# A change to a kernel

A Trainium2 kernel in raw Bass. Each change is traced through the code before it is run; then its result is given, and at the end why.

## The inputs

From the reference program:

~~~python
D_MODEL = 1024
BATCH = 1
SEQ = 512
DEPTH = 2
GRID_W = 64
CTX_LEN = 256
N_MIXERS = 2
N_FNET_LAYERS = (DEPTH + 1) // 2
N_RWKV_LAYERS = DEPTH // 2
N_VRES_LAYERS = N_RWKV_LAYERS - 1
FNET_GROUPS = 4
FNET_GROUP_DIM = D_MODEL // FNET_GROUPS
HEAD_SIZE = 64
N_HEADS = D_MODEL // HEAD_SIZE
D_DECAY_LORA = 64
D_AAA_LORA = 64
D_MV_LORA = 32
D_GATE_LORA = 128
N_DIRS = 2
N_EXPERTS = 16
D_EXPERT = 1024
CAPACITY_FACTOR = 2
NORM_EPS = 1e-6
LNX_EPS = 64e-5
HEAD_DIM = 64
N_GROUP_HEADS = 4
GROUP_WIDTH = N_GROUP_HEADS * HEAD_DIM
MIX_WIDTH = 4 * GROUP_WIDTH
MLA_Q_RANK = 256
MLA_KV_RANK = 128
MLA_NOPE = 64
MLA_ROPE = 32
MLA_V = 64
SWA_KV_HEADS = 2
SWA_WINDOW = 128
IDX_HEADS = 8
IDX_DIM = 32
DSA_TOPK = 256
FOX_HEADS = 4
D_FF = 4 * D_MODEL
ROPE_THETA = 10000.0
Q_BLOCK = 128
EPS = 1e-6
IN_WIDTH = sum(IN_SPLITS)
_drawn_inputs = setup_inputs
def setup_inputs(seed=0):
    out = dict(first_inputs(seed))
    for name, value in second_inputs(seed + 1).items():
        if name != "x":
            out[name + "_2"] = value
    return out
def setup_inputs(seed=0):
    import zlib
    import numpy as np
    out = dict(_drawn_inputs(seed))
    spreads = {}
    factors = {'ada_b': 3.033,
     'fnet_bo': 7.535,
     'rw_w1': 3.38,
     'rw_w2': 3.361,
     'rw_lnx_b': 8.0,
     'mla_q_norm_2': 8.0,
     'mla_kv_norm_2': 5.794,
     'swa_sinks_2': 8.0,
     'fox_b_f_2': 3.88}
    for name, (base, spread) in spreads.items():
        noise = np.random.default_rng([zlib.crc32(name.encode()), seed]).standard_normal(out[name].shape)
        drawn = base * np.exp(spread * noise) if base else spread * noise
        out[name] = __import__('jax').numpy.asarray(drawn.astype(out[name].dtype))
    for name, factor in factors.items():
        out[name] = (out[name] * factor).astype(out[name].dtype)
    return out
~~~

## The kernel

This version passes the check below. Parts that the changes do not touch are left out, as marked.

~~~python
import concourse.bass as bass
from concourse import mybir
from contextlib import ExitStack, contextmanager
import math
import numpy as np
D = 1024
KT = D // 128
NX, NC = 512, 256
NE = 16
CAPX, CAPC = 2 * NX // NE, 2 * NC // NE
FILL = CAPX + CAPC
HALF = 512
# ... lines 13 to 19 left out
HEADS = 4
# ... lines 21 to 167 left out
AT_BANK, AT_FREE = {}, {}
# ... lines 169 to 182 left out
class Steps:
    def __init__(self, order):
        self.order, self.last = order, 0
    def next(self, *name):
        at = place_in(self.order, name)
        n, self.last = at - self.last, at
# ... lines 189 to 194 left out
    def rest(self):
        n, self.last = len(self.order) - self.last, 0
# ... lines 197 to 201 left out
    def at(self, more=0):
        v = self.n + more
        for i, per in self.loops:
            v = i * per + v
        return v
# ... lines 207 to 239 left out
class Side:
    def __init__(self, eng, K):
        self.eng, self.K = eng, K
        self.t = {k: Tally() for k in ("slab", "filled", "fed", "asked", "answered", "nd", "na", "np", "more")}
        self.bank, self.width = 0, 8
        self.doubled = False
    def add(self, name):
        self.t[name].n += 1
        return 1
# ... lines 249 to 254 left out
    def reuses(self):
        return self.bank >= self.width
    def reused(self):
        return self.t["filled"].at(1 - self.width)
    def next_bank(self):
        self.bank += 1
        return self.K.banks[(self.bank - 1) % self.width]
# ... lines 262 to 273 left out
        at = self.slot()
# ... lines 275 to 278 left out
        first = {k: t.n for k, t in self.t.items()}
# ... lines 280 to 290 left out
def build(nc, slabs_d, vecs_d, tabs1_d, tabs2_d, aux_d, lora_d, x_d, ctx_d, out_d, kv_d):
# ... lines 292 to 296 left out
    with stack:
        def sb(name, shape):
            return stack.enter_context(nc.sbuf_tensor(name, shape, f32))
        def sem(name):
            return stack.enter_context(nc.semaphore(name))
        ring = [sb(f"ring{s}", [128, KT, HALF]) for s in range(RING)]
        resx, resc = sb("resx", [128, KT, NX]), sb("resc", [128, KT, NC])
        hx, hc = sb("hx", [128, KT, NX]), sb("hc", [128, KT, NC])
# ... lines 305 to 310 left out
        P = [stack.enter_context(nc.psum_tensor(f"bank{i}", [128, 512], f32)) for i in range(8)]
        slab_loaded = [sem(f"slab_loaded{s}") for s in range(2 * RING)]
        at_pe, at_dve, at_act, pe_steps = (sem(n) for n in ("at_pe", "at_dve", "at_act", "pe_steps"))
        rk_pe, rk_dve, rk_act, rk_pool = (sem(n) for n in ("rk_pe", "rk_dve", "rk_act", "rk_pool"))
# ... lines 315 to 320 stand in the diff
        tok_filled, tok_drained, rows_stored = (sem(n) for n in ("tok_filled", "tok_drained", "rows_stored"))
        index_summed, index_ready, gathered, pool_steps = (sem(n) for n in ("index_summed", "index_ready", "gathered", "pool_steps"))
        slab_used, filled, drained, fed, mix_used = (sem(n) for n in ("slab_used", "filled", "drained", "fed", "mix_used"))
        asked, answered, tables_loaded, aux_loaded, stored = (sem(n) for n in ("asked", "answered", "tables_loaded", "aux_loaded", "stored"))
# ... lines 325 to 341 left out
        ident, ones, headones = tab("ident"), tab("ones"), tab("headones")
# ... lines 343 to 350 left out
        segx = (resx, hx, NX, 0)
        segc = (resc, hc, NC, 1)
        sqx, sqc = cut(work, 0, KT, NX), cut(work, KT * NX, KT, NC)
        rstd = cut(work, KT * (NX + NC), NX + NC)
        sqx0, sqc0 = cut(work, 8192, KT, NX), cut(work, 8192 + KT * NX, KT, NC)
        sqx3 = cut(work, 8192, KT, NX)
# ... lines 357 to 375 left out
        FN_TILES = [(hx, 0, 128, AE, 0), (hx, 128, 128, AE, 1), (hx, 257, 128, AO, 0), (hx, 385, 127, AO, 1),
# ... lines 377 to 410 left out
        Rx, o = cut(work, 0, KT + 2, NX), (KT + 1) * NX
# ... lines 412 to 499 left out
        of, rows_b = o2, {}
# ... lines 501 to 503 left out
        sum_down = [cut(work, of + 1024 * i, 8, 128) for i in range(4)]
# ... lines 505 to 519 left out
        def down_weights(w):
            w = w[:, :, :].rearrange("p a b -> p (a b)").rearrange("p (a b) -> p a b", a=16)
            return {f"a{i + 1}{k + 1}": w[:, k:16:2, 128 * i:128 * i + 128] for i in range(2) for k in range(2)}
        sq2 = cut(work, o2, KT, NX)
# ... lines 524 to 541 left out
        lows, sums, esink = ([cut(hcf, o + at + HEADS * j, HEADS) for j in range(2)] for at in (0, 8, 16))
        rstd2 = PT[:, 0, :]
        OT = hx
# ... lines 545 to 567 left out
        def ex_count(order, l, i, name, first=0):
# ... lines 569 to 595 left out
        def _(sp):
# ... lines 597 to 605 left out
            def single(first, last, apart):
                for n in range(first, last):
                    sp.wait_ge(slab_used, n + 1 - apart)
                    load(n + RING)
            def experts(l, first, apart):
                ahead = RING if l == 0 else 2 * RING
                others = {1: ("act", "g0"), 3: ("dve", "hid0"), 5: ("act", "g1"), 7: ("dve", "hid1"), 10: ("dve", "ys0"), 11: ("dve", "ys1")}
                def pair(i, last=False):
                    by_pe = 0
                    for q in range(12):
# ... lines 616 to 627 left out
                        elif not last or q < 9:
# ... lines 629 to 679 left out
        def _(pe):
            me = Side(pe, K)
            t = me.t
            def mm(out, lhsT, rhs, k, n):
                return pe.matmul(out, lhsT, rhs, start=(k == 0), stop=(k == n - 1))
            def square_sum(k, parts):
                pe.wait_ge(norm_act, me.next("na"))
                for sq, b, n in parts:
# ... lines 688 to 693 stand in the diff
                pe.wait_ge(norm_act, me.t["na"].at(k + 1 - KT))
            def transposed(parts):
                if me.reuses():
                    pe.wait_ge(drained, me.reused())
                b = me.next_bank()
                for in_, rows, at in parts:
                    m = pe.transpose(b[0:in_.shape[1], at:at + rows], in_, ident[0:rows, 0:rows])
                m.then_inc(filled, me.add("filled"))
            def dense(segs, first=None, then=None):
                pe.wait_ge(slab_loaded[me.slot()], me.landed())
                w = me.next_slab()
                for j in range(4):
                    for h, n in segs:
                        if me.reuses():
                            pe.wait_ge(drained, me.reused())
                        b = me.next_bank()
                        for k in range(KT):
                            if first and j == 0:
                                first(k)
                            m = mm(b[:, 0:n], w[:, k, j * 128:(j + 1) * 128], h[:, k, :], k, KT)
                        m.then_inc(filled, me.add("filled"))
# ... lines 715 to 727 stand in the diff
            def ada_slab(n):
                pe.wait_ge(slab_loaded[me.slot()], me.landed())
                w = me.next_slab()
# ... lines 731 to 752 left out
            for k in range(KT):
                square_sum(k, [(sqx0, P[6], NX), (sqc0, P[7], NC)])
            me.t["na"].n += 1 + KT
            me.t["nd"].n += KT
            with me.loop("ada", ADA_SLABS // RING - 1):
                for n in range(RING):
                    pe.wait_ge(drained, me.t["filled"].at(1 - RING))
                    ada_slab(n)
            pe.wait_ge(fed, me.next("fed"))
            pe.wait_ge(drained, me.first_bank())
# ... lines 763 to 767 left out
            pe.wait_ge(drained, me.first_bank())
# ... lines 769 to 774 left out
            for pair in range(2):
                for i, (src, at, n, part, _) in enumerate(FN_TILES):
                    if me.reuses():
                        pe.wait_ge(drained, me.reused())
# ... lines 779 to 790 left out
            pe.wait_ge(drained, me.first_bank())
# ... lines 792 to 798 left out
            for g in range(4):
                for part in range(2):
                    if me.reuses():
                        pe.wait_ge(drained, me.reused())
# ... lines 803 to 809 left out
            pe.wait_ge(drained, me.reused())
            even(me.next_bank(), lambda a: a.rearrange("p (g f) -> p g f", g=4)[:, :, 128])
            pe.wait_ge(fed, me.next("fed"))
            pe.wait_ge(drained, me.first_bank())
            me.width = 6
            me.t["slab"].n += 2
            for f in range(KT):
                if f % 4 == 0:
                    pe.wait_ge(norm_pool, 3 + f // 4)
                for part in range(2):
                    if me.reuses():
                        pe.wait_ge(drained, me.reused())
# ... lines 822 to 824 left out
                        m = mm(b[:, 0:n], wsum[part][:, 4 * (f // 4) + g, 128 * (f % 4):128 * (f % 4) + 128], (FE, FO)[part][:, g, :], g, 5 - part)
                        if f == 4 and part == 1 and g == 0:
                            m.then_inc(slab_used, 3)
# ... lines 828 to 836 stand in the diff
                W = NX + NC * ctx
                me.t["nd"].n += 2 * KT
                me.t["na"].n += 1 + KT
                pe.wait_ge(drained, me.first_bank())
# ... lines 841 to 843 left out
                def htile(k, tt):
                    return hx[:, k, tt * 128:(tt + 1) * 128] if tt < 4 else hc[:, k, (tt - 4) * 128:(tt - 3) * 128]
                for k in range(KT):
                    shifted(k)
                    m = mm(P[0][0:NE, :], router[:, l, k, :], hx[:, k, :], k, KT)
# ... lines 849 to 861 left out
                for tt in range(tiles):
# ... lines 863 to 874 left out
                for j in range(4, 2 * tiles):
# ... lines 876 to 885 left out
                pe.wait_ge(tok_drained, 12 * l + 2 * tiles)
                pe.wait_ge(drained, me.first_bank())
# ... lines 888 to 901 left out
                with me.loop("expert_ctx" if ctx else "expert", NE // 2) as i:
# ... lines 903 to 935 left out
                    def turned(h):
# ... lines 937 to 1065 left out
            def banks(p, *name, after=()):
# ... lines 1067 to 1069 left out
                for engine in ("dve", "act", "pool"):
                    order = {"dve": RK_DVE, "act": RK_ACT, "pool": RK_POOL}[engine]
                    last = max(((-step[1], place_in(order, step[2:])) for step in list(after) + freed if step[0] == engine), default=None)
                    if last:
                        pe.wait_ge(*rk_done(engine, p + last[0], *order[last[1] - 1]))
# ... lines 1075 to 1160 left out
            def other_term(outs, d, b, q, part):
                c = GC * b + q
                if part == 0:
                    return heads2(outs[0][:, q * CH:(q + 1) * CH], BK[d][:, c, CH:128], Vt[:, c, :], first=q == 0, last=False, across=True)
                return heads2(outs[1][:, q * CH:(q + 1) * CH], Vt[:, c, :], QK[d][:, c - GC, :], first=q == 0, last=False, across=True)
# ... lines 1166 to 1180 left out
            def chunk_sums(p, d, b, beside=None):
# ... lines 1182 to 1185 left out
                for q, c in enumerate(chunks(b)):
                    m = heads2(outs[0][:, q * CH:(q + 1) * CH], BK[d][:, c, 0:CH], WU[:, c, CH:128], first=False, last=q == GC - 1)
# ... lines 1188 to 1190 left out
                if b:
                    for q, c in enumerate(chunks(b)):
                        m = heads2(outs[1][:, q * CH:(q + 1) * CH], WU[:, c, CH:128], QB[d][:, c - GC, :], first=False, last=q == GC - 1)
# ... lines 1194 to 1206 left out
            for p in range(KT):
                for d in range(2):
# ... lines 1209 to 1217 left out
                    for l in range(1, 6):
# ... lines 1219 to 1223 left out
                        if (d, l) == (1, 1):
                            head_sums(p, "var", sqs, "act", ("sq",))
# ... lines 1226 to 1249 left out
                chain(KT, 1, j)
            head_sums(KT, "mean", Y, "dve", ("yf", 1))
            head_sums(KT, "var", sqs, "act", ("sq",))
# ... lines 1253 to 1259 stand in the diff
                    square_sum(k, [(sq2, b, NX)])
                me.t["na"].n += 1
                me.t["nd"].n += KT
            me.t["na"].n -= 1
            def at_ready(l, *name, after=()):
                for engine, order in (("dve", AT_DVE), ("act", AT_ACT)):
                    last = max((place_in(order, step[1:]) for step in list(after) + AT_FREE.get(name, []) if step[0] == engine), default=0)
                    if last:
                        pe.wait_ge(*at_done(engine, l, *order[last - 1]))
# ... lines 1269 to 1273 left out
            with me.loop("layer", 2) as l:
                ak = Steps(AT_PE)
                def product(name, w, c0):
                    out = at_ready(l, "x", name)
                    for k in range(KT):
                        m = mm(out[:, :], w[:, k, c0:c0 + 128], hx[:, k, :], k, KT)
                    m.then_inc(at_pe, ak.one("x", name))
                def by_token(out, w, c0, n, tt):
                    for k in range(KT):
                        m = mm(out, hx[:, k, tt * 128:(tt + 1) * 128], w[:, k, c0:c0 + n], k, KT)
# ... lines 1284 to 1326 left out
                def turned(u, h):
# ... lines 1328 to 1342 left out
                def turned_rows(u):
                    out = at_ready(l, "OT", u, after=[("dve", "ev", u)])
                    for j in range(2):
                        m = pe.transpose(out[:, j * 128:(j + 1) * 128], rowsO[:, j * 128:(j + 1) * 128], ident)
                    m.then_inc(at_pe, ak.one("OT", u))
                me.t["na"].n += 1
                me.t["nd"].n += KT
                pe.wait_ge(drained, me.first_bank())
# ... lines 1351 to 1374 left out
                for j, tiles in enumerate(((0, 1), (2,))):
                    out = at_ready(l, "ss", j, after=[("act", "x", "ackv")])
                    for k, f in enumerate(tiles):
                        m = mm(out[:, :], ones, S[:, f, :], k, len(tiles))
# ... lines 1379 to 1434 left out
                for u in range(len(ATTENTION)):
                    more = u + 1 < len(ATTENTION)
                    turned(u, 0)
                    turned(u, 1)
# ... lines 1439 to 1443 left out
                    turned(u, 2)
                    times_values(u, 1)
                    turned(u, 3)
# ... lines 1447 to 1449 left out
                    times_values(u, 3).then_inc(at_pe, ak.one("A", u))
                turned_rows(len(ATTENTION) - 1)
# ... lines 1452 to 1462 stand in the diff
                            if each:
                                each(k)
                            m = mm(ff_result(n, name), left[:, k, :], right[:, k, :], k, count)
                            if name == "p3" and k == 0 and last:
                                m.then_inc(slab_used, 1)
                        return m
                    def summed(step):
                        pe.wait_ge(ff_pool, l * (4 * FF) + (4 * n + step))
                        if turned:
                            pe.wait_ge(ff_turned, l * 4 + step)
                    if n >= 2:
                        pe.wait_ge(ff_drained, l * FF + (n - 1))
                    term("p1", a["a11"], b["b11"], ready and ready(0))
                    term("p2", a["a12"], b["b21"], ready and ready(1))
                    summed(1)
                    if made is not None:
                        pe.wait_ge(ff_made, made)
# ... lines 1480 to 1487 stand in the diff
                        pe.wait_ge(ff_turned, l * 4 + 4)
                    if n >= 1:
                        pe.wait_ge(ff_act, l * (2 * FF) + 2 * n)
                    term("p4", a["a22"], b["t4"])
                    pe.wait_ge(ff_pool, l * (4 * FF) + (4 * n + 4))
                    term("p3", sums[3], b["b22"]).then_inc(ff_pe, 1)
                def input_ready(half):
                    return lambda k: scaled(4 * half + k)
                for c in range(2):
                    for sl in range(4):
                        pe.wait_ge(slab_loaded[me.slot()], me.landed())
                        w = me.next_slab()
                        for q in range(2):
                            first = (c, sl, q) == (0, 0, 0)
                            block_of(12 * c + 2 * sl + q, up_weights(w, q), [z[q] for z in sum_up], h_b,
                                     ready=input_ready if first else None, turned=first, last=q == 1)
                    for j in range(4):
                        pe.wait_ge(slab_loaded[me.slot()], me.landed())
# ... lines 1506 to 1518 stand in the diff
            me = Side(act, K)
            t = me.t
            def tile_square(k, segs, wait=True):
                if wait:
                    act.wait_ge(norm_dve, me.next("nd"))
                for res, sq in segs:
                    m = act.activation(sq[:, k, :], res[:, k, :], ACT.Square)
                m.then_inc(norm_act, me.add("na"))
            def tile_squares(segs, wait=True):
                for k in range(KT):
                    tile_square(k, segs, wait)
            def root(root, parts):
                act.wait_ge(norm_pe, me.next("np"))
                at = 0
                for b, n in parts:
                    act.activation(root[:, at:at + n], b[:, 0:n], ACT.Ln, bias=tiny, scale=1.0 / D)
                    at += n
                act.drain()
                act.activation(root[:, 0:at], root[:, 0:at], ACT.Exp, scale=-0.5).then_inc(norm_act, me.add("na"))
            def shifts(segs, l, which):
                for k in range(KT):
                    act.wait_ge(norm_dve, me.next("nd"))
                    for h, j in segs:
                        m = act.activation(h[:, k, :], h[:, k, :], ACT.Identity, bias=mod[:, l, 3 * which, k, j:j + 1])
                    m.then_inc(norm_act, me.add("na"))
            both = [(resx, sqx), (resc, sqc)]
# ... lines 1545 to 1549 left out
            root(rstd, [(P[6], NX), (P[7], NC)])
            act.wait_ge(norm_pool, 2)
            act.wait_ge(asked, me.next("asked"))
            for k in range(KT):
                act.activation(hx[:, k, 0:256], hx[:, k, 0:256], ACT.Identity, bias=mod[:, 0, 0, k, 0:1], scale=ghalf[:, k, 0:1])
                act.activation(hx[:, k, 257:512], hx[:, k, 257:512], ACT.Copy, scale=ghalf[:, k, 0:1]).then_inc(norm_act, me.add("na"))
            me.t["nd"].n += KT
# ... lines 1557 to 1561 left out
            root(rstd, [(P[6], NX), (P[7], NC)])
            shifts([(hx, 0), (hc, 1)], 0, 1)
# ... lines 1564 to 1566 left out
            def moe(l, ctx):
                tiles = 6 if ctx else 4
                act.wait_ge(asked, me.next("asked"))
                act.activation(aff[:, 0:tiles, :], aff[:, 0:tiles, :], ACT.Exp)
                act.drain().then_inc(answered, me.add("answered"))
                for j in range(2 * tiles):
# ... lines 1573 to 1579 left out
                if ctx:
                    act.wait_ge(tok_drained, 2 * tiles)
                    for tt in range(tiles):
# ... lines 1583 to 1586 left out
                with me.loop("expert_ctx" if ctx else "expert", NE // 2) as i:
# ... lines 1588 to 1593 left out
                    def turned(h):
# ... lines 1595 to 1604 left out
                    turned(0)
                    turned(1)
# ... lines 1607 to 1615 left out
            root(rstd, [(P[6], NX), (P[7], NC)])
            act.wait_ge(late_ready, 1)
            shifts([(hx, 0), (hc, 1)], 1, 0)
# ... lines 1619 to 1628 left out
            for what, half in WIDE:
                for b, m4, at, n in wide(what, half):
                    f = 4 * half + m4
                    dst = Rx[:, 1 + f, :] if what == "r" else {"k": Kst, "v": Vst}[what][:, f, at:at + n]
# ... lines 1633 to 1673 left out
            def squares(p):
                act.wait_ge(*rk_done("dve", p, "cen"))
                act.activation(sqs, Yc, ACT.Square).then_inc(rk_act, rk.next("sq"))
# ... lines 1677 to 1740 left out
                assert rk.rest() == 0
            squares(KT)
            variance_logs(KT)
# ... lines 1744 to 1750 stand in the diff
            act.wait_ge(asked, me.next("asked"))
            act.dma_start(tabs2, tabs2_d).then_inc(tables_loaded, 16)
            tile_squares([(resx, sq2)])
            root(rstd2, [(P[0], NX)])
            tile_squares([(resx, sq2)])
            with me.loop("layer", 2) as l:
                root(rstd2, [(P[7], NX)])
                me.t["nd"].n += KT
# ... lines 1759 to 1779 left out
                def exponentials(u, pair):
                    v, i = ATTENTION[u]
                    n = span(v, i)[1] - span(v, i)[0]
                    for h in pair:
# ... lines 1784 to 1787 left out
                        act.activation(S[:, h, 0:n], at_bank("L", u, h)[:, 0:n], ACT.Exp, bias=low, scale=-1.0, accum_out=sums[u % 2][:, h:h + 1])
# ... lines 1789 to 1795 left out
                def rows_back(u):
                    v, i = ATTENTION[u]
                    j = 2 * VARIANTS_OUT.index(v)
                    act.wait_ge(*at_done("pe", l, "OT", u))
                    act.activation(OT[:, j:j + 2, 128 * i:128 * i + 128], at_bank("OT", u)[:, 0:256].rearrange("p (a n) -> p a n", a=2),
# ... lines 1801 to 1816 left out
                act.activation(S[:, 0:2, :], S[:, 0:2, :], ACT.Exp, scale=-0.5).then_inc(at_act, ak.one("root"))
# ... lines 1818 to 1847 left out
                    weights_back(u, 3)
                    if more:
                        exponentials(u + 1, (2, 3))
# ... lines 1851 to 1857 stand in the diff
                        for k in (2 * (n - FF + 3), 2 * (n - FF + 3) + 1):
                            tile_square(k, [(resx, hx)])
                    act.wait_ge(ff_pe, l * FF + (n + 1))
# ... lines 1861 to 1864 left out
                for k in (KT - 2, KT - 1):
                    tile_square(k, [(resx, hx)])
            root(rstd2, [(P[7], NX)])
            for k in range(KT):
                act.wait_ge(norm_dve, me.next("nd"))
                act.dma_start(out_d[128 * k:128 * k + 128, :], hx[:, k, :]).then_inc(stored, 16)
            act.wait_ge(stored, 16 * KT)
        @block.vector
        def _(v):
# ... lines 1874 to 1888 left out
            def rooted():
                me.t["na"].n += KT + 1
                v.wait_ge(norm_act, me.t["na"].at())
            def scaled(segs, root, gain):
                for k in range(KT):
                    at = 0
                    for res, h, n, j in segs:
                        m = v.scalar_tensor_tensor(h[:, k, :], res[:, k, :], gain(k, j), root[:, at:at + n], ALU.mult, ALU.mult)
                        at += n
                    m.then_inc(norm_dve, me.add("nd"))
# ... lines 1899 to 1905 left out
            for n in range(RING):
                v.wait_ge(filled, me.next("filled"))
                v.tensor_copy(adarow[:, n * 128:(n + 1) * 128], P[n][:, 0:128])
                v.drain().then_inc(drained, 1)
            with me.loop("ada", ADA_SLABS // RING - 1) as i:
                for n in range(RING):
# ... lines 1912 to 1914 left out
                    v.drain().then_inc(drained, 1)
            v.drain().then_inc(fed, me.add("fed"))
            me.first_bank()
            for n in range(0, ADA_SLABS, 4):
# ... lines 1919 to 1922 left out
                v.drain().then_inc(drained, 1)
# ... lines 1924 to 1932 left out
            me.t["na"].n += 1 + 2 * KT
# ... lines 1934 to 1936 left out
            for k in range(KT):
                v.tensor_scalar(hc[:, k, 0:128], hc[:, k, 0:128], ghalf[:, k, 1:2], mod[:, 0, 0, k, 1:2], ALU.mult, ALU.add)
                v.tensor_scalar(hc[:, k, 129:256], hc[:, k, 129:256], ghalf[:, k, 1:2], None, ALU.mult).then_inc(norm_dve, me.add("nd"))
            me.first_bank()
            for pair in range(2):
                for _, _, n, part, j in FN_TILES:
# ... lines 1943 to 1946 left out
                    v.tensor_copy(dst, b[0:n, 0:w]).then_inc(drained, 1)
            v.drain().then_inc(fed, me.add("fed"))
            me.first_bank()
            for g in range(4):
                for dst, n in ((FE, 386), (FO, 382)):
                    v.wait_ge(filled, me.next("filled"))
                    b = me.next_bank()
                    v.tensor_copy(dst[:, g, :], b[:, 0:n]).then_inc(drained, 1)
            v.wait_ge(filled, me.next("filled"))
            v.tensor_copy(FM[0:4, :], me.next_bank()[0:4, 0:386]).then_inc(drained, 1)
            v.drain().then_inc(fed, me.add("fed"))
            me.first_bank()
            me.width = 6
            v.wait_ge(answered, me.next("answered"))
            for f in range(KT):
                for part in range(2):
                    v.wait_ge(filled, me.next("filled"))
                    b = me.next_bank()
                    for res, n, j, at in ((resx, NX, 0, 0), (resc, NC, 1, (257, 255)[part])):
                        half = n // 2
                        first, last = res[:, f, part:half + 1 - part], res[:, f, n - 1:half:-1]
# ... lines 1968 to 1970 left out
                        m = v.scalar_tensor_tensor(last, far, (mod[:, 0, 2, f, j:j + 1], ngate[:, f, j:j + 1])[part], last, ALU.mult, ALU.add)
                    m.then_inc(drained, 1)
                    d = v.drain()
                d.then_inc(norm_dve, me.add("nd"))
            me.width = 8
            def moe(l, ctx):
                tiles = 6 if ctx else 4
                W = NX + NC * ctx
                segs = [segx, segc] if ctx else [segx]
# ... lines 1980 to 1982 left out
                scaled(segs, rstd, modulated(l, 1))
# ... lines 1984 to 1993 left out
                v.drain().then_inc(drained, 1)
# ... lines 1995 to 2002 left out
                v.drain().then_inc(drained, 1)
# ... lines 2004 to 2013 left out
                v.drain().then_inc(drained, 1)
                if ctx:
                    v.wait_ge(filled, me.next("filled"))
                    v.tensor_copy(left[32:rows, 0:NC], P[0][32:rows, 0:NC])
                    v.drain().then_inc(drained, 1)
# ... lines 2019 to 2033 left out
                for b, first, n in ((P[7], 0, 4), (P[0], 4, 2))[:1 + ctx]:
                    v.wait_ge(filled, me.next("filled"))
                    v.tensor_copy(stok[:, first:first + n, 0:NE], b[:, 0:n * NE].rearrange("p (t e) -> p t e", e=NE)).then_inc(drained, 1)
# ... lines 2037 to 2099 left out
            v.drain().then_inc(norm_dve, KT)
# ... lines 2101 to 2125 left out
            for k in range(KT):
                v.wait_ge(norm_act, me.t["na"].at(k + 1 - KT))
# ... lines 2128 to 2259 left out
            for z in (Y, Rx[:, 0, :], lnx, lnxn, pp, bonus, lw, Yc, sqs, Zs, ETs):
# ... lines 2261 to 2320 left out
            normed(KT)
            with_bonus(KT)
            gated(KT)
            v.wait_ge(*rk_done("pool", KT - 1, "qm", 0, 2))
            v.drain().then_inc(slab_used, 2)
            me.first_bank()
            for f in range(KT):
                v.wait_ge(filled, me.next("filled"))
                b = me.next_bank()
                v.scalar_tensor_tensor(resx[:, f, :], b[:, :], mod[:, 1, 2, f, 0:1], resx[:, f, :], ALU.mult, ALU.add).then_inc(norm_dve, me.add("nd"))
            v.drain().then_inc(drained, KT)
            moe(1, False)
            v.drain().then_inc(asked, me.add("asked"))
            v.drain().then_inc(norm_dve, KT)
            me.t["nd"].n += KT
            rooted()
            scaled([(resx, resx, NX, 0)], rstd2, lambda k, j: vec("final_g")[:, k:k + 1])
            with me.loop("layer", 2) as l:
# ... lines 2339 to 2380 left out
                def rows_out(u):
                    v.wait_ge(*at_done("act", l, "exp", u, HEADS - 1))
                    if ATTENTION[u][0] == "swa":
                        tt(sums[u % 2], sums[u % 2], esink[u % 2], ALU.add)
                        v.drain()
                    v.reciprocal(sums[u % 2], sums[u % 2])
                    v.drain()
                    v.wait_ge(*at_done("pe", l, "A", u))
                    v.tensor_tensor(rowsO.rearrange("p (h n) -> p h n", h=HEADS), at_bank("A", u)[:, 0:256].rearrange("p (h n) -> p h n", h=HEADS),
                                    bc(sums[u % 2].unsqueeze(2), 128, HEADS, 64), ALU.mult).then_inc(at_dve, ak.one("ev", u))
# ... lines 2391 to 2395 left out
                segs = [(resx, hx, NX, 0)]
                rooted()
                scaled(segs, rstd2, lambda k, j: pv[:, k:k + 1])
# ... lines 2399 to 2422 left out
                v.wait_ge(*at_done("act", l, "root"))
# ... lines 2424 to 2465 left out
                    rows_out(u)
                    if u == 3:
                        hidden(3)
                assert ak.rest() == 0
                v.wait_ge(*at_done("act", l, "ot", len(ATTENTION) - 1))
                me.first_bank()
                for f in range(KT):
                    v.wait_ge(filled, me.next("filled"))
                    b = me.next_bank()
                    v.tensor_tensor(resx[:, f, :], resx[:, f, :], b[:, :], ALU.add).then_inc(norm_dve, me.add("nd"))
                v.drain().then_inc(drained, KT)
                rooted()
                scaled(segs, rstd2, lambda k, j: pv[:, 8 + k:9 + k])
                me.first_bank()
                v.drain()
                v.tensor_tensor(h_t["t3"], hx[:, 4:8, 256:512], hx[:, 0:4, 256:512], ALU.subtract).then_inc(ff_turned, 1)
                v.drain()
                v.tensor_tensor(h_t["t1"], hx[:, 0:4, 256:512], hx[:, 0:4, 0:256], ALU.subtract).then_inc(ff_turned, 1)
                v.drain()
                v.tensor_tensor(h_t["t2"], hx[:, 4:8, 256:512], h_t["t1"], ALU.subtract).then_inc(ff_turned, 1)
                v.drain()
                v.tensor_tensor(h_t["t4"], h_t["t2"], hx[:, 4:8, 0:256], ALU.subtract).then_inc(ff_turned, 1)
# ... lines 2488 to 2507 left out
                for c in range(2):
                    for i in range(8):
                        b11, b21, b22, t1, t2, t3, t4 = (rows_b[name][:, i, :] for name in RB)
# ... lines 2511 to 2521 left out
                    for j in range(4):
                        near, far = slice(0, 256), slice(256, 512)
                        combined(12 * c + 8 + j, lambda: plus(resx[:, 2 * j, near], c11, resx[:, 2 * j, near]))
                        for k, half, part in ((2 * j, far, c12), (2 * j + 1, near, c21), (2 * j + 1, far, c22)):
                            m = plus(resx[:, k, half], part, resx[:, k, half])
                            if c and half == far:
                                m.then_inc(norm_dve, me.add("nd"))
                        v.drain()
            rooted()
            scaled([(resx, hx, NX, 0)], rstd2, lambda k, j: vec("final2")[:, k:k + 1])
        @block.gpsimd
        def _(pool):
            me = Side(pool, K)
            pool.wait_ge(norm_act, KT + 1)
            for res, u, n, at in ((resx, ux, NX, 0), (resc, uc, NC, NX)):
                pool.tensor_tensor(u, res[:, :, :], rstd[:, at:at + n].unsqueeze(1).to_broadcast([128, KT, n]), ALU.mult)
            pool.drain()
            for u, h, n, j in ((ux, hx, NX, 0), (uc, hc, NC, 1)):
# ... lines 2540 to 2549 left out
            for half in range(2):
                pool.wait_ge(slab_loaded[me.slot()], me.landed())
# ... lines 2552 to 2557 stand in the diff
                pool.sem_inc(pool_steps)
                pool.indirect_dma_start(rowsx, None, rows_d, bass.IndirectOffsetOnAxis(index[:, 0:1], 0)).then_inc(gathered, 16)
# ... lines 2560 to 2579 left out
            rk.last = len(RK_POOL) - 2
# ... lines 2581 to 2583 left out
            for p in range(KT):
                for d in range(2):
# ... lines 2586 to 2599 left out
                                pool.drain()
                                m = pool.tensor_tensor(XT[:, cs_, :], NL[:, cs_, :], eye2.unsqueeze(1).to_broadcast([128, GC, CH]), ALU.add)
                            m.then_inc(rk_pool, rk.one("nl", d, l, b))
# ... lines 2603 to 2611 stand in the diff
                    pool.drain()
                    pool.tensor_tensor(s2, s1, a["a11"], ALU.subtract).then_inc(ff_pool, 1)
                    pool.drain()
                    pool.tensor_tensor(s4, a["a12"], s2, ALU.subtract).then_inc(ff_pool, 1)
                for c in range(2):
                    for sl in range(4):
                        pool.wait_ge(slab_loaded[me.slot()], me.landed())
                        w = me.next_slab()
                        for q in range(2):
# ... lines 2621 to 2625 left out
                            sums(up_weights(w, q), *(z[q] for z in sum_up))
                    for j in range(4):
                        n = 12 * c + 8 + j
                        pool.wait_ge(slab_loaded[me.slot()], me.landed())
# ... lines 2630 to 2635 stand in the diff
    f = np.float32
    p = np.arange(128)
    t1 = {}
    t1["ident"] = np.eye(128)
    t1["ones"] = np.ones((128, 128))
# ... lines 2641 to 2658 left out
        half = d // 2
# ... lines 2660 to 2676 left out
    first = np.zeros((128, 4096))
    def put(name, a, w):
        lo = FN[name][0]
        for j, at in enumerate(range(0, a.shape[0], 128)):
            part = a[at:at + 128]
            first[0:part.shape[0], lo + j * w:lo + j * w + w] = part
    def angles(rows, cols, n):
        return 2 * np.pi * (np.outer(rows, cols) % n) / n
    put("C", np.cos(angles(np.arange(256), np.arange(129), 256)), 129)
    put("S", np.sin(angles(np.arange(256), np.arange(128), 256)), 128)
    for name, T, at in (("x", 512, 0), ("c", 256, 257)):
        half = T // 2
# ... lines 2689 to 2694 left out
def lay_out(i):
# ... lines 2696 to 2700 left out
    def add(w):
        nonlocal n
        k, cols = w.shape
        for c in range(0, cols, 512):
            part = w[:, c:c + 512]
            slabs[n].reshape(128, 8, 512)[:, 0:k // 128, 0:part.shape[1]] = part.reshape(k // 128, 128, -1).transpose(1, 0, 2)
            n += 1
# ... lines 2708 to 2745 left out
    cols = [np.arange(e - s, e) for s, e in zip(sizes, ends)]
    (acq, ackv, akr, bq, bk, bv, cq, ck, cv, cqi, cki, cw, dq, dk, dv, df) = cols
# ... lines 2748 to 2772 left out
    def tiles(v):
# ... lines 2774 to 2776 left out
    parts = {
# ... lines 2778 to 2804 left out
~~~

## The check

Each version is built for the chip and then run in the instruction-level simulator with its race detector on. The run must end, and the outputs must be finite and agree with the reference within bounds. A version can fail by a data race, a semaphore race, a deadlock, NaN or inf, wrong values, a read of memory that it has not written, or a refusal by the build. The simulator fills memory that was never written with NaN and refuses most reads of bytes that still belong to an earlier tile. The race detector takes semaphore waits and drains, with what follows from them, as order. Queue order serves between TensorE's matmuls and transposes, except in the row-tile case below; on another engine it does not order a compute instruction's write after an earlier compute instruction's read, whatever the distance. It also counts as data races, when nothing orders them, two engines on one PSUM bank and 32-partition quadrant, reads included; two matmuls from different row tiles of one tiling mode into one bank and quadrant; and two Pool instructions in which different Q7 cores both read or both write the same 16 partitions, the cores being counted from each operand's start partition. A wait on an engine's compute instruction covers its earlier compute instructions. Most reads of SBUF or PSUM bytes last written under another tensor's name are refused, padding included.

## Change 1, to the kernel above

~~~diff
--- before.py
+++ after.py
@@ -315,6 +315,7 @@
         kv_staged, kv_stored, k_loaded, v_loaded, g_loaded = (sem(n) for n in ("kv_staged", "kv_stored", "k_loaded", "v_loaded", "g_loaded"))
         ex_filled, ex_drained, ex_drained_act = (sem(n) for n in ("ex_filled", "ex_drained", "ex_drained_act"))
         norm_dve, norm_act, norm_pe, norm_pool = (sem(n) for n in ("norm_dve", "norm_act", "norm_pe", "norm_pool"))
+        squares_added = sem("squares_added")
         late_summed, late_copied, late_turned, late_placed, late_ready = (sem(n) for n in ("late_summed", "late_copied", "late_turned", "late_placed", "late_ready"))
         mix_filled, mix_drained = sem("mix_filled"), sem("mix_drained")
         ff_pe, ff_act, ff_drained, ff_made, ff_pool, ff_turned = (sem(n) for n in ("ff_pe", "ff_act", "ff_drained", "ff_made", "ff_pool", "ff_turned"))
@@ -688,6 +689,17 @@
                     m = mm(b[:, 0:n], ones, sq[:, k, 0:n], k, KT)
                 if k == KT - 1:
                     m.then_inc(norm_pe, me.add("np"))
+            def added_squares(n, parts):
+                pe.wait_ge(squares_added, n)
+                for sq, b, cols in parts:
+                    mm(b[:, 0:cols], ones, sq[:, 0, 0:cols], 0, 2)
+            def last_squares(tiles, parts):
+                for k in tiles:
+                    pe.wait_ge(norm_act, me.t["na"].at(k + 1))
+                    for sq, b, cols in parts:
+                        m = pe.matmul(b[:, 0:cols], ones, sq[:, k, 0:cols], start=False, stop=(k == KT - 1))
+                m.then_inc(norm_pe, me.add("np"))
+                me.t["na"].n += KT
             def scaled(k):
                 pe.wait_ge(norm_dve, me.t["nd"].at(k + 1 - KT))
             def shifted(k):
@@ -715,13 +727,11 @@
                     if then:
                         then(j)
                 pe.drain().then_inc(slab_used, 1)
-            def dense_summed(segs, parts):
-                def lagged(j):
-                    if 4 * half + j:
-                        square_sum(4 * half + j - 1, parts)
+            def dense_summed(segs, parts, n):
                 for half in range(2):
-                    dense(segs, then=lagged)
-                square_sum(KT - 1, parts)
+                    dense(segs)
+                added_squares(n, parts)
+                last_squares([KT - 1], parts)
             pe.wait_ge(tables_loaded, 64)
             pe.wait_ge(answered, 1)
             pe.wait_ge(fed, me.next("fed"))
@@ -828,9 +838,8 @@
                     if part == 0:
                         m = mm(b[:, 0:n], w128[0:4, 128 * f:128 * f + 128], FM[0:4, :], 4, 5)
                     m.then_inc(filled, me.add("filled"))
-                if f:
-                    square_sum(f - 1, [(sqx, P[6], NX), (sqc, P[7], NC)])
-            square_sum(KT - 1, [(sqx, P[6], NX), (sqc, P[7], NC)])
+            added_squares(1, [(sqx, P[6], NX), (sqc, P[7], NC)])
+            last_squares([KT - 1], [(sqx, P[6], NX), (sqc, P[7], NC)])
             me.width = 8
             def moe(l, ctx):
                 tiles = 6 if ctx else 4
@@ -1253,7 +1262,9 @@
             gate_product(KT)
             pe.wait_ge(*rk_done("dve", KT, "res"))
             me.first_bank()
-            dense_summed([(Rx[:, 1:KT + 1, :], NX)], [(sqx3, P[0], NX)])
+            me.width = 7
+            dense_summed([(Rx[:, 1:KT + 1, :], NX)], [(sqx3, P[7], NX)], 2)
+            me.width = 8
             moe(1, False)
             for b in (P[0], P[7]):
                 for k in range(KT):
@@ -1452,11 +1463,13 @@
                 assert ak.rest() == 0
                 pe.wait_ge(*at_done("act", l, "ot", len(ATTENTION) - 1))
                 me.first_bank()
-                dense_summed([(OT, NX)], [(sq2, P[0], NX)])
+                me.width = 7
+                dense_summed([(OT, NX)], [(sq2, P[7], NX)], l * 2 + 3)
+                me.width = 8
                 me.t["na"].n += 1
                 me.t["nd"].n += 2 * KT
                 pe.wait_ge(drained, me.first_bank())
-                def block_of(n, a, sums, b, ready=None, turned=None, made=None, between=None, last=True):
+                def block_of(n, a, sums, b, ready=None, turned=None, made=None, last=True):
                     def term(name, left, right, each=None):
                         count = left.shape[1]
                         for k in range(count):
@@ -1480,8 +1493,6 @@
                     term("p7", sums[2], b["t3"])
                     summed(2)
                     term("p5", sums[0], b["t1"])
-                    if between:
-                        between()
                     summed(3)
                     term("p6", sums[1], b["t2"])
                     if turned:
@@ -1506,13 +1517,9 @@
                         w = me.next_slab()
                         def rows_ready(second):
                             return lambda k: pe.wait_ge(ff_made, l * 48 + (24 * c + 3 * k + 1 + second))
-                        def tiles_summed():
-                            for k in (2 * j - 2, 2 * j - 1):
-                                square_sum(k, [(hx, P[7], NX)])
-                        block_of(12 * c + 8 + j, down_weights(w), sum_down, rows_b, ready=rows_ready if j == 0 else None, made=l * 48 + (24 * c + 24) if j == 0 else None,
-                                 between=tiles_summed if c and j else None)
-                for k in (KT - 2, KT - 1):
-                    square_sum(k, [(hx, P[7], NX)])
+                        block_of(12 * c + 8 + j, down_weights(w), sum_down, rows_b, ready=rows_ready if j == 0 else None, made=l * 48 + (24 * c + 24) if j == 0 else None)
+                added_squares(l * 2 + 4, [(hx, P[7], NX)])
+                last_squares([KT - 2, KT - 1], [(hx, P[7], NX)])
                 me.t["nd"].n += KT
         @block.scalar
         def _(act):
@@ -1744,7 +1751,7 @@
             variance_roots(KT)
             affine(KT)
             tile_squares([(resx, sqx3)])
-            root(rstd, [(P[0], NX)])
+            root(rstd, [(P[7], NX)])
             act.wait_ge(late_ready, 2)
             shifts([(hx, 0)], 1, 1)
             moe(1, False)
@@ -1851,7 +1858,7 @@
                 rows_back(len(ATTENTION) - 1)
                 assert ak.rest() == 0
                 tile_squares([(resx, sq2)])
-                root(rstd2, [(P[0], NX)])
+                root(rstd2, [(P[7], NX)])
                 me.t["nd"].n += KT
                 for n in range(FF):
                     if n > FF - 4:
@@ -2552,6 +2559,17 @@
                 w = me.next_slab()
                 pool.tensor_tensor(wsum[0][:, 4 * half:4 * half + 4, :], w[:, 0:4, :], w[:, 4:8, :], ALU.add)
                 pool.tensor_tensor(wsum[1][:, 4 * half:4 * half + 4, :], w[:, 0:4, :], w[:, 4:8, :], ALU.subtract).then_inc(norm_pool, 1)
+            def squares_summed(tiles, parts):
+                for k in tiles:
+                    pool.wait_ge(norm_act, me.t["na"].at(k + 1))
+                    for sq in parts:
+                        if k > 1:
+                            pool.drain()
+                        m = pool.tensor_tensor(sq[:, 0, :], sq[:, 0, :], sq[:, k, :], ALU.add)
+                return m
+            me.t["na"].n = 1 + 2 * KT
+            squares_summed(range(1, KT - 1), [sqx, sqc])
+            pool.drain().then_inc(squares_added, 1)
             pool.wait_ge(rows_stored, 96)
             with pool.Fori(0, NE // 2) as i:
                 pool.wait_ge(index_ready, i + 1)
@@ -2603,9 +2621,17 @@
                     masked_scores(p, 1 - d, 1)
                     masked_scores(p, 1 - d, 2)
                 assert rk.rest() == 0
+            me.t["na"].n = 3 * (1 + 2 * KT)
+            squares_summed(range(1, KT - 1), [sqx3])
+            pool.drain().then_inc(squares_added, 1)
             me.t["slab"].n = SLABS - 2 * LAYER_SLABS - NE * EXPERT_SLABS // 2
+            me.t["na"].n += (1 + 2 * KT) + 2 * (1 + KT)
             with me.loop("layer", 2) as l:
                 me.t["slab"].n += 8
+                me.t["na"].n += 1
+                squares_summed(range(1, KT - 1), [sq2])
+                pool.drain().then_inc(squares_added, 1)
+                me.t["na"].n += KT + 1
                 def sums(a, s1, s2, s3, s4):
                     pool.tensor_tensor(s3, a["a11"], a["a21"], ALU.subtract).then_inc(ff_pool, 1)
                     pool.tensor_tensor(s1, a["a21"], a["a22"], ALU.add).then_inc(ff_pool, 1)
@@ -2630,6 +2656,10 @@
                         w = me.next_slab()
                         pool.wait_ge(ff_pe, l * FF + n)
                         sums(down_weights(w), *sum_down)
+                        if c and j:
+                            m = squares_summed([k for k in (2 * j - 2, 2 * j - 1) if k], [hx])
+                m.then_inc(squares_added, 1)
+                me.t["na"].n += KT
         if K.wrong:
             raise ValueError(f"counts of the loops: {sorted(K.wrong)}")
 def shape_tables():
~~~

### Trace

1. The diff, hunk by hunk.
- A new semaphore `squares_added`.
- PE helpers `added_squares` (wait `squares_added`, matmul of `sq[:, 0]` with start) and `last_squares` (wait `norm_act`, remaining tiles, `norm_pe`).
- `dense_summed` loses its lagged `square_sum` calls and gains `n`.
- FNet residual: sums of `sqx`, `sqc` into P[6], P[7] move after the loop.
- RWKV output projection: `me.width = 7` on PE, squares into P[7] in place of P[0], then width 8.
- Attention output projection: the same, with count `l * 2 + 3`.
- FF: `between` is removed and the hx squares come at the end, count `l * 2 + 4`.
- ACT: two `root` calls read P[7].
- Pool: `squares_summed` adds tiles in place into tile 0, at FNet, RWKV, each attention layer, and in the FF loop.
- No hunk touches the vector block.

2. FNet site, counts. ACT's `norm_act` is 8 squares + 1 root + 8 scaled tiles = 17. Pool sets `1 + 2 * KT` = 17, and for k=1 waits 19, which is the square of tile 1. The last, k=6, waits 24. PE's own count before the sum is 8 + 9 = 17, and `last_squares([7])` waits 25. The tallies meet.

3. FNet site, data. Pool reads and writes `sq[:, 0, :]`. Does each add see the previous one? For k>1 a `pool.drain()` precedes every add. At k=1 the inputs come from ACT and the wait covers them. `pool.drain().then_inc(squares_added, 1)` gives 1 and PE waits 1. Tile 0 holds tiles 0..6, and tile 7 is added with `start=False`. P[6] and P[7] are outside `me.width = 6`. Operands are fp32 in SBUF, legal for Pool. ACT's root waits for PE's `norm_pe`, which follows `squares_added`, so later users of the region are behind Pool's reads.

4. RWKV site, Pool. The base `3 * (1 + 2 * KT)` is 51. ACT has done three groups of 8 squares + root + 8 shifts, also 51. Pool then publishes 2, and PE waits 2. This closes provided that PE and DVE get through the projection.

5. RWKV site, banks. PE runs `me.first_bank()`, then width 7. `reuses()` is `self.bank >= self.width`, and `next_bank` gives `banks[(self.bank - 1) % self.width]`. The projection has 2 halves × 4 column tiles × 1 segment = 8 outputs. Outputs 0 to 6 take bank counts 0..6 and need no wait. Before output 7 the bank count is 7, so `7 >= 7` holds and PE issues `pe.wait_ge(drained, me.reused())`.
With B for the `filled` tally at the start of the projection, it stands at B+7 here. `reused()` is `at(1 - self.width)` = B+7-6 = B+1. PE therefore needs one `drained` increment from this projection.

6. Who gives that increment? The DVE code is:
`for f in range(KT): v.wait_ge(filled, me.next("filled"))` … `.then_inc(norm_dve, me.add("nd"))`, and only after the loop `v.drain().then_inc(drained, KT)`. Per tile it raises `norm_dve`, not `drained`. So `drained` stays at B until all eight tiles are taken. At f=7 DVE waits `filled` ≥ B+8.
The eighth `filled` comes from output 7, which PE issues only after the wait on B+1. PE waits for DVE and DVE waits for PE.

7. Can `drained` already be above B? PE uses waits such as `pe.wait_ge(drained, me.first_bank())`, and the printed DVE code adds one per filled bank or KT per eight, so the two are meant to agree at phase ends. The body of `first_bank` is left out; its use immediately before fresh banks, with a separate `me.width` assignment, shows that it restarts the bank count. The old code at width 8 reached a bank count of 7 for the last tile, below 8, so it never waited. That is why the single `drained` increment at the end worked. The old square sum in P[0] began inside this projection, after `norm_act` had followed `norm_dve` of the first tile, so it did not need `drained` either.

8. Could DVE's banks matter first? DVE remains at width 8, so for f=7 it would read P[7] while PE's output 7 would go to P[0]. That would be a wrong tile plus a conflict with the squares bank, but DVE is still in its wait for f=7. This second fault lies behind the hang.

9. Attention site. PE again uses width 7 over 8 outputs, and DVE again ends with `v.drain().then_inc(drained, KT)`. The same cycle stands there, though it is never reached.

10. Pool's tally near the layer loop. It goes 51 + 17 + 18 = 86, then +1 gives 87. ACT goes 68 + 9 + 8 = 85, then its root gives 86. Pool is one ahead, so for k=1 it waits 89, where tile 1's square is 88. For k=6 it waits 94, the value of tile 7's square, which does arrive. In FF, k=5 waits for square 6; ACT makes that after block 23, whose Pool sums are issued before the wait. These late waits cost time and form no cycle. Per-layer growth is 1 + 9 + 8 = 18, the same as ACT's 1 + 8 + 1 + 8.

11. FF squares. j=1 adds k=1, j=2 adds 2 and 3, j=3 adds 4 and 5. PE then takes tile 0 with start, and tiles 6 and 7. `m.then_inc(squares_added, 1)` yields 4 and 6 for the two layers, matching `l * 2 + 4`. Drains stand before every k>1.

12. Weighing. The FNet phase closes on its counts and drains. The first fault met is at the RWKV output projection: PE waits for `drained` B+1 before the eighth tile, and DVE gives `drained` only after the eighth tile. It depends on no timing and occurs on every schedule. The bank mismatch on DVE comes after it. The forecast is a hang.

Verdict before the run: it deadlocks (chance of passing: 3 in 100).

### Result

The version deadlocked.

~~~text
DeadlockException: Deadlock detected!
simulate(): machine quiescent with 42 timeline(s) still parked — deadlock:
  core 0 I-17575: parked on SemWait { wait: SyncWait { sync_type: semaphore, id: 149, ant_name: Some("drained"), wait_mode: sem_ge_imm, wait_value: Some(61), wait_reg: None }, receive_overhead_ns: 29 }
  core 0 I-23306: parked on SemWait { wait: SyncWait { sync_type: semaphore, id: 122, ant_name: Some("norm_dve"), wait_mode: sem_ge_imm, wait_value: Some(48), wait_reg: None }, receive_overhead_ns: 8 }
  core 0 I-27482: parked on SemWait { wait: SyncWait { sync_type: semaphore, id: 148, ant_name: Some("filled"), wait_mode: sem_ge_imm, wait_value: Some(68), wait_reg: None }, receive_overhead_ns: 7 }
[cut]
~~~

## Trying a fix

Steps 5 and 6 found this fault: with B = 60, PE is I-17575 (`drained` 61) and DVE is I-23306's neighbour I-27482 (`filled` 68); `norm_dve` 48 is likely ACT's. The repair restores eight banks with squares in P[0], also at step 9's site.

~~~diff
--- before.py
+++ after.py
@@ -1263,7 +1263,5 @@
             pe.wait_ge(*rk_done("dve", KT, "res"))
             me.first_bank()
-            me.width = 7
-            dense_summed([(Rx[:, 1:KT + 1, :], NX)], [(sqx3, P[7], NX)], 2)
-            me.width = 8
+            dense_summed([(Rx[:, 1:KT + 1, :], NX)], [(sqx3, P[0], NX)], 2)
             moe(1, False)
             for b in (P[0], P[7]):
@@ -1464,7 +1462,5 @@
                 pe.wait_ge(*at_done("act", l, "ot", len(ATTENTION) - 1))
                 me.first_bank()
-                me.width = 7
-                dense_summed([(OT, NX)], [(sq2, P[7], NX)], l * 2 + 3)
-                me.width = 8
+                dense_summed([(OT, NX)], [(sq2, P[0], NX)], l * 2 + 3)
                 me.t["na"].n += 1
                 me.t["nd"].n += 2 * KT
@@ -1752,5 +1748,5 @@
             affine(KT)
             tile_squares([(resx, sqx3)])
-            root(rstd, [(P[7], NX)])
+            root(rstd, [(P[0], NX)])
             act.wait_ge(late_ready, 2)
             shifts([(hx, 0)], 1, 1)
@@ -1859,5 +1855,5 @@
                 assert ak.rest() == 0
                 tile_squares([(resx, sq2)])
-                root(rstd2, [(P[7], NX)])
+                root(rstd2, [(P[0], NX)])
                 me.t["nd"].n += KT
                 for n in range(FF):
~~~

At width 8 the eighth output sees a bank count of 7 and does not wait, and DVE's P[7] matches. `squares_added` follows Pool's wait for the square of tile 6, hence DVE's read of P[0], so the sum may overwrite that bank. Pool's tally, one ahead in the layers, waits later for squares that still arrive. The main risk is a left-out user of `work` or `hx` that races with Pool's in-place sums, which the hang would have hidden. Chance of passing: 83 in 100.

The patched version passed the check.

The run confirms that both projections, moved back to eight banks and P[0], end with correct values; the patched version was not run on a chip. The patch cures the fault and gives up only the move of these sums to P[7]. The two sites were not tested apart. Pool's tally in the layers, one too high, could still be mended at `2 * (1 + KT)`.

## Why change 1 failed

A producer that waits to reuse a bank needs an increment that its consumer gives without first waiting for that same output. The printed DVE loops break this rule for width 7, because `v.drain().then_inc(drained, KT)` stands after the last tile. Before the change, eight outputs had eight banks, so no such wait was issued. A chip would hang too: the Trainium skill's "Debugging Trainium Hangs" names unsatisfiable semaphore waits as a cause of hangs.

The trace in hindsight. Steps 5 and 6 decided it, and they hold. Step 7 rested on the left-out body of `first_bank`; the message bears out its answer: `drained` was still below 61, so it did not stand above B.

Step 8's second fault, DVE taking the eighth tile from P[7] while PE puts it in P[0], was never run. The patched version removes it by returning PE to width 8, at which DVE had stayed. Step 9's cycle in the attention projection was not reached before the deadlock, and the same edit removes it there.

Step 10's recount holds: Pool starts the layer's squares at 87, ACT at 86, so the waits are one late and form no cycle. The patched version keeps that tally and ends.

To carry over. When a rotation of banks is narrowed, count the outputs of each phase against the new width: for each reuse, find the increment that its wait needs and check that the consumer can give it without that output. Check also that the consumer's rotation is narrowed with the producer's.
